# A change to a kernel

A Trainium2 kernel in raw Bass. Each change is traced through the code before it is run; then its result is given, and at the end why.

## The inputs

From the reference program:

~~~python
D_MODEL = 2048
BATCH = 1
SEQ = 256
DEPTH = 2
EXPAND = 2
W_MIX = EXPAND * D_MODEL
W_CONV = W_MIX // 2
CONV_GROUPS = 16
CONV_WIDTH = 3
N_RET_HEADS = 8
W_RET = W_MIX - W_CONV
RET_DV = W_RET // N_RET_HEADS
RET_DK = RET_DV // 2
W_QK = N_RET_HEADS * RET_DK
RET_CHUNK = 128
ROPE_THETA = 10000.0
NORM_EPS = 1e-6
W_IN_SPLITS = (W_CONV, W_CONV, W_CONV, W_CONV, W_QK, W_QK, W_RET, W_RET)
W_IN_TOTAL = sum(W_IN_SPLITS)
kernel_name = "hybrid_shortconv_retention_parallel_heads"
_drawn_inputs = setup_inputs
def setup_inputs(seed: int = 0) -> dict:
    key = jax.random.key(seed)
    ks = jax.random.split(key, 12)
    f32 = jnp.float32
    x = jax.random.normal(ks[0], (BATCH, SEQ, D_MODEL), f32)
    c = jax.random.normal(ks[1], (BATCH, D_MODEL), f32)
    offset = jax.random.randint(ks[2], (BATCH, 1), 0, 1024, dtype=jnp.int32)
    positions = jnp.arange(SEQ, dtype=jnp.int32)[None, :] + offset
    norm_pre = 1.0 + 0.05 * jax.random.normal(ks[3], (DEPTH, D_MODEL), f32)
    norm_post = 1.0 + 0.05 * jax.random.normal(ks[4], (DEPTH, D_MODEL), f32)
    w_ada = 0.1 * D_MODEL ** -0.5 * jax.random.normal(ks[5], (DEPTH, D_MODEL, 3 * D_MODEL), f32)
    b_ada = 0.01 * jax.random.normal(ks[6], (DEPTH, 3 * D_MODEL), f32)
    w_in = D_MODEL ** -0.5 * jax.random.normal(ks[7], (DEPTH, D_MODEL, W_IN_TOTAL), f32)
    conv_w = CONV_WIDTH ** -0.5 * jax.random.normal(ks[8], (DEPTH, CONV_WIDTH, W_CONV), f32)
    gn_gain = 1.0 + 0.05 * jax.random.normal(ks[9], (DEPTH, W_RET), f32)
    w_out = W_MIX ** -0.5 * jax.random.normal(ks[10], (DEPTH, W_MIX, D_MODEL), f32)
    return {"x": x, "c": c, "positions": positions, "norm_pre": norm_pre, "norm_post": norm_post,
            "w_ada": w_ada, "b_ada": b_ada, "w_in": w_in, "conv_w": conv_w,
            "gn_gain": gn_gain, "w_out": w_out}
def setup_inputs(seed=0):
    import zlib
    import numpy as np
    out = dict(_drawn_inputs(seed))
    spreads = {}
    factors = {'norm_pre': 6.423, 'norm_post': 8.0, 'b_ada': 3.971, 'gn_gain': 200.0}
    for name, (base, spread) in spreads.items():
        noise = np.random.default_rng([zlib.crc32(name.encode()), seed]).standard_normal(out[name].shape)
        drawn = base * np.exp(spread * noise) if base else spread * noise
        out[name] = __import__('jax').numpy.asarray(drawn.astype(out[name].dtype))
    for name, factor in factors.items():
        out[name] = (out[name] * factor).astype(out[name].dtype)
    return out
~~~

## The kernel

This version passes the check below. Parts that the changes do not touch are left out, as marked.

~~~python
import math
from contextlib import ExitStack
import numpy as np
import concourse.bass as bass
from concourse import mybir
F32 = mybir.dt.float32
F32R = mybir.dt.float32r
I32 = mybir.dt.int32
ALU = mybir.AluOpType
ACT = mybir.ActivationFunctionType
P = 128
D = 2048
S = 256
LAYERS = 2
KT = D // P
NT = S // P
W_CONV = 2048
HEADS = 8
DK, DV = 128, 256
W_QK = HEADS * DK
CONV_K = 3
EPS = 1e-6
COL_GB, COL_GC, COL_U, COL_G = 0, W_CONV, 2 * W_CONV, 3 * W_CONV
COL_Q = 4 * W_CONV
COL_V = COL_Q + 2 * W_QK
COL_GR = COL_V + HEADS * DV
BLK = 512
TILES = BLK // P
CK = 4
GROUPS = KT // CK
SLOTS = 4
QK, VV, GC, UU, GB, GG, GR = range(7)
BLOCKS = 7
TURNS = 4
CH_TURN = BLOCKS * GROUPS
CH_OUT = (2 * D // (CK * P)) * (D // BLK)
OUT_CH = 2 * D // (CK * P)
CH_LAYER = TURNS * CH_TURN + CH_OUT
POOL_G = 3
SQUARE_ORDER = (0, 1, 3, 2)
LEAD = 4
COL = 32
ADA_START = 8
ADA_TURN = (3, 1)
Z_TURN = 26
Z_OUT = D // P
Z_LAYER = TURNS * Z_TURN + Z_OUT
LO_TURN = 24
LO_LAYER = TURNS * LO_TURN + Z_OUT
PRM_B, PRM_PRE, PRM_POST, PRM_GN, PRM_C, PRM_CW = 0, 96, 128, 160, 192, 208
PRM = 304
def ada_before(layer):
    n = ADA_TURN[layer] * GROUPS
    at = [0] * (CH_TURN + LEAD)
    for i in range(n):
        at[LEAD + 1 + (i * (CH_TURN - LEAD)) // n] += 1
    return at
def mod_points(layer):
    return (GC, GB, GR) if layer == 0 else (GR,)
def build(nc, x, c, positions, norm_pre, norm_post, w_ada, b_ada, w_in, conv_w, gn_gain, w_out,
          consts, decay, out):
    ctx = ExitStack()
    with ctx:
        def sb(name, shape, dt=F32):
            return ctx.enter_context(nc.sbuf_tensor(name, shape, dt))
        def sem(name):
            return ctx.enter_context(nc.semaphore(name))
        xT = sb("xT", [P, KT, S])
        H = sb("H", [P, KT, 2 * S], F32R)
        Y2 = sb("Y2", [P, KT, 2 * S], F32R)
        yr = sb("yr", [P, KT, S])
        stage = sb("stage", [P, SLOTS, CK, BLK])
# ... lines 73 to 76 left out
        bufC = sb("bufC", [P, 4, S])
        cu = sb("cu", [P, 4, S + 2])
        v_sb = sb("v_sb", [P, NT, 2 * DV])
        sg = sb("sg", [P, 4, S])
        p_sb = sb("p_sb", [P, 2, 3 * P])
        lo_sb = sb("lo_sb", [P, 2, S])
        dec = sb("dec", [P, 2, S])
        cos_t = sb("cos_t", [P, S])
        sin_t = sb("sin_t", [P, S])
        acc = sb("acc", [P, BLK])
# ... lines 87 to 94 left out
        c_cols = sb("c_cols", [P, KT, COL])
# ... lines 96 to 105 left out
        Z = [ctx.enter_context(nc.psum_tensor(f"Z{t}", [P, 2 * S], F32)) for t in range(4)]
        SC = [ctx.enter_context(nc.psum_tensor(f"SC{t}", [P, 2 * S], F32)) for t in range(2)]
        IN = [ctx.enter_context(nc.psum_tensor(f"IN{t}", [P, 2 * S], F32)) for t in range(2)]
        s_par = sem("params_loaded")
        s_x = sem("x_loaded")
        s_pos = sem("positions_loaded")
        s_dec = sem("decay_loaded")
        s_stage = [sem(f"stage_loaded{i}") for i in range(SLOTS)]
        s_k = [sem(f"k_columns_loaded{i}") for i in range(GROUPS)]
        s_used = sem("stage_used")
# ... lines 116 to 119 left out
        s_z = sem("z_free")
        s_swap = sem("qk_swapped")
        s_rope = sem("rope_done")
        s_sgr = sem("silu_gr_done")
        s_sc = sem("scores_done")
        s_p = sem("p_done")
        s_in = sem("inner_done")
        s_mv = sem("head_stats_done")
        s_rs = sem("head_rstd_done")
        s_yn = sem("heads_normalised")
        s_tr = sem("heads_transposed")
        s_yr = sem("yret_done")
# ... lines 132 to 139 left out
        s_acc = sem("ada_acc_done")
# ... lines 141 to 156 left out
        s_adapart = sem("ada_chunk_multiplied")
# ... lines 158 to 176 left out
        s_held = {e: sem(f"{e}_held") for e in ("sp", "dve", "pool")}
        block = ctx.enter_context(nc.Block())
        def hold(eng, name):
            eng.sem_inc(s_held[name], 1)
        class Steps:
            def __init__(self, eng, s):
                self.eng, self.s, self.n, self.turn, self.per = eng, s, 0, None, 0
            def then(self, ins):
                ins.then_inc(self.s, 1)
                self.n += 1
                self.last = self.n if self.turn is None else self.n + self.turn * self.per
            def wait(self):
                self.eng.wait_ge(self.s, self.last)
            def loop(self, turn, per):
                self.turn, self.per, self.at = turn, per, self.n
            def end(self, turns):
                assert self.n - self.at == self.per, (self.n - self.at, self.per)
                self.n += self.per * (turns - 1)
                self.turn = None
        def stage_pos(layer, j, w):
            base = ADA_START * GROUPS
            for earlier in range(layer):
                base += TURNS * (CH_TURN + ADA_TURN[earlier] * GROUPS) + CH_OUT
            return base + w + sum(ada_before(layer)[:w + 1]) + j * (CH_TURN + ADA_TURN[layer] * GROUPS)
        def out_pos(layer, nb, w):
            return stage_pos(layer, TURNS, 0) + OUT_CH * nb + w
        def ck(layer, j, w):
            return CH_LAYER * layer + w + j * CH_TURN
        def ck_out(layer, nb, w):
            return CH_LAYER * layer + TURNS * CH_TURN + w + nb * OUT_CH
        def z_at(layer, j, b):
            return 4 + Z_LAYER * layer + 4 * b - (2 if b > VV else 0) + j * Z_TURN
        def zlo_at(layer, j, b):
            return LO_LAYER * layer + 4 * b - (4 if b > VV else 0) + j * LO_TURN
        def z_out(layer, nb):
            return 4 + Z_LAYER * layer + TURNS * Z_TURN + nb * 4
        def zlo_out(layer, nb):
            return LO_LAYER * layer + TURNS * LO_TURN + nb * 4
        def ada_no(layer, j, m):
            return ADA_START + (TURNS * ADA_TURN[0] if layer else 0) + m + j * ADA_TURN[layer]
        def ada_bank(b):
            return SC[1] if b == GC else IN[1]
        def out_banks(g):
            return (Z[0:2], Z[2:4], SC, Z[0:2])[g]
        ADA_WHAT = (((0, 2), (1, 1), (1, 0)), ((1, 2),))
        @block.sync
        def _(sp):
            def load(slot, pos, dst, src, first=False):
                if not first:
                    sp.wait_ge(s_used, pos - SLOTS + 1)
                    hold(sp, "sp")
                sp.dma_start(dst, src).then_inc(s_stage[slot], 16)
            def rows(w, kc):
                return w[kc * CK * P:(kc + 1) * CK * P, :].rearrange("(a p) n -> p a n", p=P)
            sp.dma_start(ident[:, :], consts).then_inc(s_par, 16)
            pr = yr[:, :, :].rearrange("p t s -> p (t s)")
            for l in range(LAYERS):
# ... lines 234 to 239 left out
                sp.dma_start(bufA[48 * l:48 * l + 48, 2, 0:P],
                             conv_w[l, :, :].rearrange("k (r q) -> (k r) q", q=P)).then_inc(s_par, 16)
            sp.dma_start(bufA[96:112, 1, 0:P], c[0, :].rearrange("(r q) -> r q", q=P)).then_inc(s_par, 16)
            pos = 0
            for g in range(GROUPS):
                for part in (1, 0):
                    for kc in range(GROUPS):
                        col = part * D + g * BLK
                        if pos >= SLOTS:
                            sp.wait_ge(s_adapart, pos - SLOTS + 1)
                        load(pos % SLOTS, pos, stage[:, pos % SLOTS, :, :],
                             rows(w_ada[0, :, :], kc)[:, :, col:col + BLK], first=True)
                        if pos == SLOTS - 1:
                            for i in range(NT):
                                sp.dma_start(pr[:, i * D:(i + 1) * D], x[0, i * P:(i + 1) * P, :]).then_inc(s_x, 16)
                        pos += 1
            sp.wait_ge(s_adapart, GROUPS * ADA_START)
            sp.dma_start(dec[:, :, :], decay[0, :, :, :]).then_inc(s_dec, 16)
            for l in range(LAYERS):
                before = ada_before(l)
                with sp.Fori(0, TURNS) as j:
                    slot0 = stage_pos(l, 0, 0) % SLOTS
                    assert slot0 == 0
                    ada = 0
                    for w in range(CH_TURN):
                        for i in range(before[w]):
                            al, part = ADA_WHAT[l][ada // GROUPS]
                            rel = stage_pos(l, 0, w) - before[w] + i
                            p = stage_pos(l, j, w) - before[w] + i
                            load(rel % SLOTS, p, stage[:, rel % SLOTS, :, :],
                                 rows(w_ada[al, :, :], ada % GROUPS)[:, :, bass.ds(j * BLK + part * D, BLK)])
                            ada += 1
                        rel, p = stage_pos(l, 0, w), stage_pos(l, j, w)
                        b, kc = divmod(w, GROUPS)
                        dst = stage[:, rel % SLOTS, :, :]
                        src = rows(w_in[l, :, :], kc)
                        if b == QK:
                            sp.wait_ge(s_used, p - SLOTS + 1)
                            hold(sp, "sp")
                            sp.dma_start(dst[:, :, 0:2 * DK], src[:, :, bass.ds(j * 2 * DK + COL_Q, 2 * DK)])\
                                .then_inc(s_stage[rel % SLOTS], 16)
                            sp.dma_start(dst[:, :, 2 * DK:], src[:, :, bass.ds(j * 2 * DK + COL_Q + W_QK, 2 * DK)])\
                                .then_inc(s_k[kc], 16)
                        else:
                            col = {VV: COL_V, GR: COL_GR, GC: COL_GC, UU: COL_U, GB: COL_GB, GG: COL_G}[b]
                            load(rel % SLOTS, p, dst, src[:, :, bass.ds(j * BLK + col, BLK)])
                        if w == CH_TURN - 4:
                            sp.wait_ge(s_p, 2 * TURNS * l + 2 + 2 * j)
                            hold(sp, "sp")
                            sp.dma_start(dec[:, :, :], decay[bass.ds(j + 1, 1), :, :, :]
                                         .rearrange("o p h s -> p (o h) s")).then_inc(s_dec, 16)
                for kc in range(GROUPS):
                    sp.sem_inc(s_k[kc], 16)
                with sp.Fori(0, D // BLK) as nb:
# ... lines 294 to 296 left out
            for g in range(GROUPS):
                for i in range(NT):
                    sp.wait_ge(s_oc[i], g + 1)
                    sp.dma_start(out[0, i * P:(i + 1) * P, g * BLK:(g + 1) * BLK],
                                 stage[:, i, g, :]).then_inc(s_out, 16)
            sp.wait_ge(s_out, 16 * GROUPS * NT)
        @block.scalar
        def _(act):
            def split(slot, value, w, n, block=GROUPS):
                parity = w % 2
                act.wait_ge(s_stage[slot], value)
                for h in range(2):
                    act.wait_ge(s_pe, 4 * n + (4 if h or w % block == 1 else 2))
                    nc.scalar.copy(w_hi[:, 2 * parity + h, :, :],
                                   stage[:, slot, 2 * h:2 * h + 2, :]).then_inc(s_hi, 1)
            def z_low(pe, t, zlo, z):
                act.wait_ge(s_pe, pe)
                act.wait_ge(s_z, z)
                nc.scalar.copy(lo_sb[:, t % 2, :], Z[t][:, S:2 * S]).then_inc(s_zlo, 1)
            def ada_hi(k):
                act.wait_ge(s_acc, k + 1)
                act.wait_ge(s_mm, k)
                nc.scalar.copy(acc_hi[:, :], acc[:, :]).then_inc(s_ahi, 1)
            def x_squares(base, k):
                for i, g in enumerate(SQUARE_ORDER):
                    if k and g == POOL_G:
                        act.wait_ge(s_xp, k)
                    else:
                        act.wait_ge(s_xn, base + g + 1)
                    if i >= 2:
                        act.wait_ge(s_xsum, KT * k + 4 * (i - 1))
                    nc.scalar.activation((bufA, bufB)[i % 2][:, :, :], xT[:, 4 * g:4 * g + 4, :],
                                         ACT.Square).then_inc(s_xsq, 1)
            def h_hi(l, g):
                for t in range(4):
                    k = 4 * g + t
                    act.wait_ge(s_hf, KT * l + k + 1)
                    nc.scalar.activation(H[:, k, 0:S], (bufA, bufB)[g % 2][:, t, :], ACT.Identity,
                                         bias=mod[:, 48 * l + k:48 * l + k + 1]).then_inc(s_hhi, 1)
            act.dma_start(bufC[:, 0, :].bitcast(I32),
                          positions.rearrange("a s -> (a s)").partition_broadcast(P)).then_inc(s_pos, 16)
            act.wait_ge(s_tpc, 4)
            nc.scalar.activation(c_cols[:, :, 0], prm[:, PRM_C:PRM_C + KT], ACT.Silu).then_inc(s_cs, 1)
            nc.scalar.activation(c_silu[:, :], prm[:, PRM_C:PRM_C + KT], ACT.Silu).then_inc(s_cs, 1)
            for g in range(GROUPS):
                for i in range(2):
                    act.wait_ge(s_tp, 3 + 2 * g + i + 1)
                    nc.scalar.copy(xT[:, 4 * g + 2 * i:4 * g + 2 * i + 2, :],
                                   (SC, IN)[g % 2][i][:, :].rearrange("p (t s) -> p t s", t=2)).then_inc(s_xc, 1)
            act.wait_ge(s_xc, 2 * GROUPS)
            act.sem_inc(s_xn, GROUPS)
            def first_split(l, w):
                p = stage_pos(l, 0, w)
                act.wait_ge(s_k[w], 16 * ((TURNS + 1) * l + 1))
                split(p % SLOTS, 16 * (p // SLOTS + 1), w, ck(l, 0, w))
            x_squares(0, 0)
# ... lines 353 to 355 left out
            act.wait_ge(s_tab, 1)
            nc.scalar.activation(sin_t[:, :], bufC[:, 1, :], ACT.Sin).then_inc(s_sin, 1)
            nc.scalar.activation(cos_t[:, :], bufC[:, 1, :], ACT.Sin, scale=0.5).then_inc(s_sin, 1)
            for g in range(1, GROUPS):
                ada_hi(2 * g)
                ada_hi(2 * g + 1)
                if g == GROUPS - 1:
                    first_split(0, 0)
                h_hi(0, g)
            for l in range(LAYERS):
                before = ada_before(l)
                span = CH_TURN + ADA_TURN[l] * GROUPS
                if l:
                    for g in range(GROUPS):
                        h_hi(l, g)
                for w in range(1 if l == 0 else 2, LEAD):
                    first_split(l, w)
                with act.Fori(0, TURNS) as j:
                    seen = 0
                    for w in range(LEAD, CH_TURN + LEAD):
                        rel = stage_pos(l, 0, w)
                        if w >= CH_TURN:
                            act.wait_ge(s_k[w - CH_TURN], j * 16 + 16 * ((TURNS + 1) * l + 2))
                        split(rel % SLOTS, j * (16 * span // SLOTS) + 16 * (rel // SLOTS + 1), w, ck(l, j, w))
                        seen += before[w]
# ... lines 381 to 383 left out
                        if (b, w % GROUPS) == (GC, 3):
                            act.wait_ge(s_rs, TURNS * l + 1 + j)
                            for q in range(4):
                                ins = nc.scalar.activation(bufC[:, q, :], IN[q // 2][:, (q % 2) * DV:(q % 2 + 1) * DV],
                                                           ACT.Identity, bias=nb4[:, q:q + 1], scale=rs4[:, q:q + 1])
                            ins.then_inc(s_yn, 1)
                        if (b, w % GROUPS) == (GG, 3):
                            act.wait_ge(s_y, TURNS * l + 1 + j)
                            nc.scalar.copy(Y2[:, bass.ds(j * 4, 4), 0:S], bufC[:, :, :]).then_inc(s_yhi, 1)
                        if w % GROUPS:
                            continue
# ... lines 395 to 457 left out
        def _(dve):
            me = Steps(dve, s_vd)
            V = nc.vector
            def split(slot, parity, n, rest=None):
                for h in range(2):
                    dve.wait_ge(s_hi, 2 * n + h + 1)
                    ins = V.tensor_tensor(w_lo[:, 2 * parity + h, :, :], stage[:, slot, 2 * h:2 * h + 2, :],
                                          w_hi[:, 2 * parity + h, :, :].bitcast(F32), ALU.subtract)
                    ins.then_inc(s_lo, 1)
                if rest:
                    rest()
                dve.wait_ge(s_lo, 2 * n + 2)
                used(2 if rest else 1)
# ... lines 471 to 484 left out
            def ada_low(k):
                dve.wait_ge(s_ahi, k + 1)
                V.tensor_tensor(acc_lo[:, :], acc[:, :], acc_hi[:, :].bitcast(F32), ALU.subtract).then_inc(s_alo, 1)
            def used(count=1):
                dve.sem_inc(s_used, count)
            def mods(k, col, bank):
                dve.wait_ge(s_mm, k + 1)
                V.tensor_tensor(mod[:, bass.ds(col, 4)], ada_bank(bank)[:, 0:8:2], prm[:, bass.ds(col, 4)], ALU.add)\
                    .then_inc(s_mod, 1)
            def z_out_of(t, zlo, dst):
                dve.wait_ge(s_zlo, zlo)
                V.tensor_tensor(dst, Z[t][:, 0:S], lo_sb[:, t % 2, :], ALU.add).then_inc(s_z, 1)
            def rstd(k, bank):
                by_token = diag.rearrange("p (i q) -> p i q", i=NT)
                every = ident[:, 0:P].rearrange("p (o q) -> p o q", o=1).broadcast_to([P, NT, P])
                me.then(V.tensor_tensor(by_token, bank[:, 0:S].rearrange("p (i q) -> p i q", i=NT), every, ALU.mult))
                me.wait()
                me.then(V.tensor_reduce(var2[:, :], by_token, mybir.AxisListType.X, ALU.add))
                me.wait()
                me.then(V.tensor_scalar(var2[:, :], var2[:, :], 1.0 / D, EPS, ALU.mult, ALU.add))
                me.wait()
                dve.sem_inc(s_var, 1)
                dve.wait_ge(s_pow, k)
                for i in range(NT):
                    ins = V.tensor_scalar(diag[:, i * P:(i + 1) * P], ident[:, 0:P], rs2[:, i:i + 1], None, ALU.mult)
                ins.then_inc(s_diag, 1)
                dve.wait_ge(s_rt, k)
            def spread(bank):
                return bank[:, S:2 * S].rearrange("p (o s) -> p o s", o=1).broadcast_to([P, 4, S])
            def h_scale(l, g):
                gains = ga[:, 4 * g:4 * g + 4]
                me.then(V.scalar_tensor_tensor(gains, mod[:, 48 * l + KT + 4 * g:48 * l + KT + 4 * g + 4],
                                               1.0, prm[:, PRM_PRE + KT * l + 4 * g:PRM_PRE + KT * l + 4 * g + 4],
                                               ALU.add, ALU.mult))
                me.wait()
                for t in range(4):
                    k = 4 * g + t
                    V.scalar_tensor_tensor((bufA, bufB)[g % 2][:, t, :], xT[:, k, :], ga[:, k:k + 1], SC[0][:, S:2 * S],
                                           ALU.mult, ALU.mult).then_inc(s_hf, 1)
            def h_low(l, g):
                for t in range(4):
                    k = 4 * g + t
                    dve.wait_ge(s_hhi, KT * l + k + 1)
                    V.scalar_tensor_tensor(H[:, k, S:2 * S], (bufA, bufB)[g % 2][:, t, :], mod[:, 48 * l + k:48 * l + k + 1],
                                           H[:, k, 0:S].bitcast(F32), ALU.add, ALU.subtract).then_inc(s_h, 1)
# ... lines 530 to 546 left out
            for k in range(ADA_START):
                g, part = k // 2, 1 - k % 2
                dve.wait_ge(s_adapart, GROUPS * (k + 1))
                V.tensor_copy(acc[:, :], Z[2 + k % 2][:, :]).then_inc(s_acc, 1)
                ada_low(k)
                mods(k, KT * part + 4 * g, 1)
                if k == 1:
                    dve.wait_ge(s_xsum, KT)
                    rstd(1, SC[0])
                if k == ADA_START - 1:
                    split(stage_pos(0, 0, 0) % SLOTS, 0, ck(0, 0, 0))
                if part == 0:
                    dve.wait_ge(s_mod, k + 1)
                    h_scale(0, g)
                    h_low(0, g)
            for l in range(LAYERS):
                yhi0 = l * (TURNS + GROUPS)
                before = ada_before(l)
                span = CH_TURN + ADA_TURN[l] * GROUPS
                for w in range(1 if l == 0 else 2, LEAD):
                    split(stage_pos(l, 0, w) % SLOTS, w % 2, ck(l, 0, w))
                with dve.Fori(0, TURNS) as j:
                    me.loop(j, PER_TURN[l])
                    seen = 0
# ... lines 571 to 647 left out
                def out_block(nb, first=False, last=False):
                    for w in range(LEAD if first else 1, OUT_CH + (0 if last and l == LAYERS - 1 else 1)):
                        split(w % SLOTS, w % 2, ck_out(l, nb, w))
                        if first and w < LEAD + GROUPS:
                            q = 4 * (w - LEAD)
                            dve.wait_ge(s_yhi, yhi0 + TURNS + w - LEAD + 1)
                            V.tensor_tensor(H[:, q:q + 4, S:2 * S], yr[:, q:q + 4, :],
                                            H[:, q:q + 4, 0:S].bitcast(F32), ALU.subtract).then_inc(s_hr, 1)
                    for t in range(TILES):
                        z_out_of(t, zlo_out(l, nb) + t + 1,
                                 yr[:, bass.ds(nb * 4 + t, 1), :].rearrange("p o s -> p (o s)"))
# ... lines 659 to 687 left out
        def _(pool):
            me = Steps(pool, s_pd)
            G = nc.gpsimd
            def step(ins):
                me.then(ins)
                me.wait()
            def rstd(k):
                pool.wait_ge(s_var, k)
                G.tensor_tensor(rs2[:, :], var2[:, :], mhalf[:, 0:NT], ALU.pow).then_inc(s_pow, 1)
# ... lines 697 to 723 left out
            def all4(t):
                return t[:, :].rearrange("p (o s) -> p o s", o=1).broadcast_to([P, 4, S])
# ... lines 726 to 766 left out
        def _(pe):
            T = nc.tensor
            I = ident[:, 0:P]
            def order(tiles, last):
                if last:
                    return [(t, a) for t in range(tiles) for a in range(CK)]
                return [(t, 2 * h + a) for h in range(2) for t in range(tiles) for a in range(2)]
            def chunk(parity, n, kc, rhs, z, nk=GROUPS, h=None):
                for t, a in order(TILES, kc == nk - 1):
                    if kc == 0 and a == 0:
                        pe.wait_ge(s_z, z(t))
                    if t == 0 and a % 2 == 0:
                        pe.wait_ge(s_lo, 2 * n + a // 2 + 1)
                        if h is not None:
                            pe.wait_ge(s_h, h + CK * kc + a + 2)
                    wh = w_hi[:, 2 * parity + a // 2, a % 2, t * P:(t + 1) * P]
                    wl = w_lo[:, 2 * parity + a // 2, a % 2, t * P:(t + 1) * P]
                    act = rhs(CK * kc + a)
                    start = kc == 0 and a == 0
                    stop = kc == nk - 1 and a == CK - 1
                    if start:
                        T.matmul(Z[t][:, :], wh, act, start=True, stop=False)
                    ins = T.matmul(Z[t][:, 0:S], wl, act[:, 0:S], start=False, stop=False)
                    if not start:
                        ins = T.matmul(Z[t][:, :], wh, act, start=False, stop=stop)
                    if kc == nk - 1 and a == CK - 1:
                        ins.then_inc(s_pe, 1)
                    elif kc < nk - 1 and a % 2 and t == TILES - 1:
                        ins.then_inc(s_pe, 2)
            def v_chunk(parity, n, kc, z):
                for i, a in order(NT, kc == GROUPS - 1):
                    if kc == 0 and a == 0:
                        pe.wait_ge(s_z, z(i))
                    if i == 0 and a % 2 == 0:
                        pe.wait_ge(s_lo, 2 * n + a // 2 + 1)
                    wh = w_hi[:, 2 * parity + a // 2, a % 2, :]
                    wl = w_lo[:, 2 * parity + a // 2, a % 2, :]
                    hh = H[:, CK * kc + a, i * P:(i + 1) * P]
                    hl = H[:, CK * kc + a, S + i * P:S + (i + 1) * P]
                    T.matmul(Z[i][:, :], hh, wh, start=kc == 0 and a == 0, stop=False)
                    T.matmul(Z[i][:, :], hh, wl, start=False, stop=False)
                    ins = T.matmul(Z[i][:, :], hl, wh, start=False,
                                   stop=kc == GROUPS - 1 and a == CK - 1)
                    if kc == GROUPS - 1 and a == CK - 1:
                        ins.then_inc(s_pe, 2)
                    elif kc < GROUPS - 1 and a % 2 and i == NT - 1:
                        ins.then_inc(s_pe, 2)
            def ada_sum(k, b):
                pe.wait_ge(s_alo, k + 1)
                for t in range(TILES):
                    T.matmul(ada_bank(b)[:, 2 * t:2 * t + 2], acc_hi[:, t * P:(t + 1) * P], ones_r[:, :], start=True, stop=False)
                    ins = T.matmul(ada_bank(b)[:, 2 * t:2 * t + 2], acc_lo[:, t * P:(t + 1) * P], ones_r[:, :], start=False, stop=True)
                ins.then_inc(s_mm, 1)
            def spread(k, banks):
                pe.wait_ge(s_diag, k)
                for bank, done in zip(banks, (s_rt, s_rt2)):
                    T.matmul(bank[:, S:2 * S], ones[:, :], diag, start=True, stop=True).then_inc(done, 1)
            def keep_clock(n):
                for _ in range(n):
                    T.matmul(Z[0][:, 0:P], ones[:, :], ones[:, :], start=True, stop=True)
            def x_sum(k):
                for g in range(GROUPS):
                    pe.wait_ge(s_xsq, GROUPS * k + g + 1)
                    for t in range(4):
                        T.matmul(SC[0][:, 0:S], ones[:, :], (bufA, bufB)[g % 2][:, t, :], start=g == 0 and t == 0,
                                 stop=g == 3 and t == 3).then_inc(s_xsum, 1)
# ... lines 833 to 835 left out
            def x_transposes():
                pe.wait_ge(s_x, 32)
                rows = yr[:, :, :].rearrange("p t s -> p (t s)")
                for g in range(GROUPS):
# ... lines 840 to 845 left out
                                ins = T.transpose((SC, IN)[g % 2][i][:, q * S + tok * P:q * S + (tok + 1) * P],
                                                  rows[:, col:col + P], I)
                        ins.then_inc(s_tp, 1)
            pe.sem_inc(s_pe, 8)
            pe.wait_ge(s_tpc, 5)
            pe.wait_ge(s_cs, 2)
            for k in range(ADA_START):
                if k >= 2:
                    pe.wait_ge(s_acc, k - 1)
                for kc in range(GROUPS):
                    pe.wait_ge(s_stage[kc], 16 * (k + 1))
                    for a in range(CK):
                        ins = T.matmul(Z[2 + k % 2][COL * a:COL * (a + 1), :], c_cols[:, CK * kc + a, :], stage[:, kc, a, :],
                                       start=kc == 0, stop=kc == GROUPS - 1)
                    ins.then_inc(s_adapart, 1)
                    if (k, kc) == (3, 0):
                        spread(1, SC[:1])
# ... lines 863 to 867 left out
                    if k > 1:
                        pe.wait_ge(s_mod, k - 1)
                    ada_sum(k - 1, GR)
            pe.wait_ge(s_mod, ADA_START - 1)
            ada_sum(ADA_START - 1, GR)
            for l in range(LAYERS):
                with nc.Fori(0, TURNS, engines=(mybir.EngineType.PE,), hint_back_edge=True) as j:
                    for b in range(BLOCKS):
                        pb = b - 1 if b else GR
                        z0 = z_at(l, j, b) - (2 if pb == VV else 4)
                        for kc in range(GROUPS):
                            w = GROUPS * b + kc
                            z = lambda t: z0 + min(t + 1, 2 if pb == VV else 4)
                            if b == VV:
                                v_chunk(w % 2, ck(l, j, w), kc, z)
                            else:
                                chunk(w % 2, ck(l, j, w), kc, lambda k: H[:, k, :], z, h=KT * l if b == QK else None)
                        if b == VV:
                            pe.wait_ge(s_rope, TURNS * l + 1 + j)
                            pe.wait_ge(s_yr, 4 * TURNS * l + 4 + 4 * j)
                            for h in range(2):
                                q, k = bufC[:, h, :], bufC[:, 2 + h, :]
                                T.matmul(SC[h][:, 0:S], k[:, 0:P], q, start=True, stop=True)
                                T.matmul(SC[h][:, S:S + P], k[:, P:S], q[:, P:S], start=True, stop=True).then_inc(s_sc, 1)
                        if b == GC:
                            for h in range(2):
                                pe.wait_ge(s_p, 2 * TURNS * l + h + 1 + 2 * j)
                                pe.wait_ge(s_z, z_at(l, j, GC))
                                v0, v1 = (v_sb[:, i, h * DV:(h + 1) * DV] for i in range(NT))
                                T.matmul(IN[h][:, 0:DV], p_sb[:, h, 0:P], v0, start=True, stop=True)
                                T.matmul(IN[h][:, DV:2 * DV], p_sb[:, h, P:2 * P], v0, start=True, stop=False)
                                T.matmul(IN[h][:, DV:2 * DV], p_sb[:, h, 2 * P:3 * P], v1, start=False, stop=True)\
                                    .then_inc(s_in, 1)
                        if b == UU:
                            pe.wait_ge(s_yn, TURNS * l + 1 + j)
                            for h in range(2):
                                for e in range(2):
                                    for i in range(NT):
                                        ins = T.transpose(SC[h][:, e * S + i * P:e * S + (i + 1) * P],
                                                          bufC[:, 2 * h + i, e * P:(e + 1) * P], I)
                                ins.then_inc(s_tr, 1)
                        if b in mod_points(l):
                            ada_sum(ada_no(l, j, mod_points(l).index(b)), b)
                def src(k):
                    return Y2[:, k, :] if k < KT else H[:, k - KT, :]
                for nb in range(D // BLK):
                    if nb == 1:
                        pe.wait_ge(s_mod, ada_no(l, TURNS, 0))
                    for w in range(OUT_CH):
                        if nb == 0:
# ... lines 918 to 921 left out
                        chunk(w % 2, ck_out(l, nb, w), w, src, lambda t: z_out(l, nb) - 4 + t + 1, nk=OUT_CH)
                pe.wait_ge(s_opre, (D // BLK - 1) * (l + 1))
                for t in range(2):
                    T.matmul(IN[0][:, 0:S], ones[:, :], bufB[:, t, :], start=t == 0, stop=False)
# ... lines 926 to 949 left out
PER_TURN = [ADA_TURN[l] * GROUPS * CK + 4 + (CONV_K - 1) * TILES for l in range(LAYERS)]
FRONT = 3
CONV_STEPS = ((UU, 2), (GB, 0), (GB, 2))
# ... lines 953 to 961 left out
    dec = np.where(diff[None] >= 0, gamma[:, None, None] ** np.maximum(diff, 0)[None], 0.0) * DK ** -0.5
    dec = dec.reshape(TURNS, 2, P, S).transpose(0, 2, 1, 3)
    dec = np.concatenate([dec, dec[:1]])
    return cst, np.ascontiguousarray(dec.astype(np.float32))
_INS = ["x", "c", "positions", "norm_pre", "norm_post", "w_ada", "b_ada", "w_in", "conv_w", "gn_gain", "w_out"]
def kernel(**inputs):
# ... lines 968 to 971 left out
    for name in _INS:
        a = np.ascontiguousarray(inputs[name])
        arrays[f"in_{name}"] = a
        args.append(nc.dram_tensor(f"in_{name}", a.shape, mybir.dt.from_np(a.dtype), kind="ExternalInput").ap())
    for name, a in zip(("consts", "decay"), constants()):
        arrays[name] = a
        args.append(nc.dram_tensor(name, a.shape, F32, kind="ExternalInput").ap())
    args.append(nc.dram_tensor("out", (1, S, D), F32, kind="ExternalOutput").ap())
# ... lines 980 to 983 left out
~~~

## The check

Each version is built for the chip and then run in the instruction-level simulator with its race detector on. The run must end, and the outputs must be finite and agree with the reference within bounds. A version can fail by a data race, a semaphore race, a deadlock, NaN or inf, wrong values, a read of memory that it has not written, or a refusal by the build. The simulator fills memory that was never written with NaN and refuses most reads of bytes that still belong to an earlier tile. The race detector takes semaphore waits and drains, with what follows from them, as order. Queue order serves between TensorE's matmuls and transposes, except in the row-tile case below; on another engine it does not order a compute instruction's write after an earlier compute instruction's read, whatever the distance. It also counts as data races, when nothing orders them, two engines on one PSUM bank and 32-partition quadrant, reads included; two matmuls from different row tiles of one tiling mode into one bank and quadrant; and two Pool instructions in which different Q7 cores both read or both write the same 16 partitions, the cores being counted from each operand's start partition. A wait on an engine's compute instruction covers its earlier compute instructions. Most reads of SBUF or PSUM bytes last written under another tensor's name are refused, padding included.

## Change 1, to the kernel above

~~~diff
--- before.py
+++ after.py
@@ -198,6 +198,10 @@
             for earlier in range(layer):
                 base += TURNS * (CH_TURN + ADA_TURN[earlier] * GROUPS) + CH_OUT
             return base + w + sum(ada_before(layer)[:w + 1]) + j * (CH_TURN + ADA_TURN[layer] * GROUPS)
+        def start_pos(w):
+            return GROUPS * (ADA_START - LEAD + 1) + w * (GROUPS + 1)
+        def start_ada_pos(k, kc):
+            return GROUPS * k + kc + max(0, k - (ADA_START - LEAD))
         def out_pos(layer, nb, w):
             return stage_pos(layer, TURNS, 0) + OUT_CH * nb + w
         def ck(layer, j, w):
@@ -214,6 +218,8 @@
             return LO_LAYER * layer + TURNS * LO_TURN + nb * 4
         def ada_no(layer, j, m):
             return ADA_START + (TURNS * ADA_TURN[0] if layer else 0) + m + j * ADA_TURN[layer]
+        def row_bank(k):
+            return Z[2 + k] if k < 2 else (IN[0], SC[1])[k % 2]
         def ada_bank(b):
             return SC[1] if b == GC else IN[1]
         def out_banks(g):
@@ -240,54 +246,68 @@
                 sp.dma_start(bufA[48 * l:48 * l + 48, 2, 0:P],
                              conv_w[l, :, :].rearrange("k (r q) -> (k r) q", q=P)).then_inc(s_par, 16)
             sp.dma_start(bufA[96:112, 1, 0:P], c[0, :].rearrange("(r q) -> r q", q=P)).then_inc(s_par, 16)
+            def load_qk(l, j, kc, slot):
+                dst, src = stage[:, slot, :, :], rows(w_in[l, :, :], kc)
+                sp.dma_start(dst[:, :, 0:2 * DK], src[:, :, bass.ds(j * 2 * DK + COL_Q, 2 * DK)])\
+                    .then_inc(s_stage[slot], 16)
+                sp.dma_start(dst[:, :, 2 * DK:], src[:, :, bass.ds(j * 2 * DK + COL_Q + W_QK, 2 * DK)])\
+                    .then_inc(s_k[kc], 16)
             pos = 0
-            for g in range(GROUPS):
-                for part in (1, 0):
-                    for kc in range(GROUPS):
+            for k in range(ADA_START):
+                g, part = k // 2, 1 - k % 2
+                for kc in range(GROUPS + (1 if k >= ADA_START - LEAD else 0)):
+                    first_w = k - (ADA_START - LEAD)
+                    if pos >= SLOTS:
+                        if pos - SLOTS in [start_pos(w) for w in range(LEAD)]:
+                            sp.wait_ge(s_used, GROUPS * ADA_START + first_w)
+                        else:
+                            old = pos - SLOTS - sum(start_pos(w) < pos - SLOTS for w in range(LEAD))
+                            sp.wait_ge(s_adapart, old + 1)
+                    if kc == GROUPS:
+                        assert pos == start_pos(first_w)
+                        load_qk(0, 0, first_w, pos % SLOTS)
+                    else:
+                        assert pos == start_ada_pos(k, kc)
                         col = part * D + g * BLK
-                        if pos >= SLOTS:
-                            sp.wait_ge(s_adapart, pos - SLOTS + 1)
                         load(pos % SLOTS, pos, stage[:, pos % SLOTS, :, :],
                              rows(w_ada[0, :, :], kc)[:, :, col:col + BLK], first=True)
-                        if pos == SLOTS - 1:
-                            for i in range(NT):
-                                sp.dma_start(pr[:, i * D:(i + 1) * D], x[0, i * P:(i + 1) * P, :]).then_inc(s_x, 16)
-                        pos += 1
+                    if pos == SLOTS - 1:
+                        for i in range(NT):
+                            sp.dma_start(pr[:, i * D:(i + 1) * D], x[0, i * P:(i + 1) * P, :]).then_inc(s_x, 16)
+                    pos += 1
             sp.wait_ge(s_adapart, GROUPS * ADA_START)
             sp.dma_start(dec[:, :, :], decay[0, :, :, :]).then_inc(s_dec, 16)
+            def turn(l, j, first=0):
+                before = ada_before(l)
+                ada = 0
+                for w in range(first, CH_TURN):
+                    for i in range(before[w]):
+                        al, part = ADA_WHAT[l][ada // GROUPS]
+                        rel = stage_pos(l, 0, w) - before[w] + i
+                        p = stage_pos(l, j, w) - before[w] + i
+                        load(rel % SLOTS, p, stage[:, rel % SLOTS, :, :],
+                             rows(w_ada[al, :, :], ada % GROUPS)[:, :, bass.ds(j * BLK + part * D, BLK)])
+                        ada += 1
+                    slot, p = stage_pos(l, 0, w) % SLOTS, stage_pos(l, j, w)
+                    b, kc = divmod(w, GROUPS)
+                    if b == QK:
+                        sp.wait_ge(s_used, p - SLOTS + 1)
+                        hold(sp, "sp")
+                        load_qk(l, j, kc, slot)
+                    else:
+                        col = {VV: COL_V, GR: COL_GR, GC: COL_GC, UU: COL_U, GB: COL_GB, GG: COL_G}[b]
+                        load(slot, p, stage[:, slot, :, :],
+                             rows(w_in[l, :, :], kc)[:, :, bass.ds(j * BLK + col, BLK)])
+                    if w == CH_TURN - 4:
+                        sp.wait_ge(s_p, 2 * TURNS * l + 2 + 2 * j)
+                        hold(sp, "sp")
+                        sp.dma_start(dec[:, :, :], decay[bass.ds(j + 1, 1), :, :, :]
+                                     .rearrange("o p h s -> p (o h) s")).then_inc(s_dec, 16)
             for l in range(LAYERS):
-                before = ada_before(l)
-                with sp.Fori(0, TURNS) as j:
-                    slot0 = stage_pos(l, 0, 0) % SLOTS
-                    assert slot0 == 0
-                    ada = 0
-                    for w in range(CH_TURN):
-                        for i in range(before[w]):
-                            al, part = ADA_WHAT[l][ada // GROUPS]
-                            rel = stage_pos(l, 0, w) - before[w] + i
-                            p = stage_pos(l, j, w) - before[w] + i
-                            load(rel % SLOTS, p, stage[:, rel % SLOTS, :, :],
-                                 rows(w_ada[al, :, :], ada % GROUPS)[:, :, bass.ds(j * BLK + part * D, BLK)])
-                            ada += 1
-                        rel, p = stage_pos(l, 0, w), stage_pos(l, j, w)
-                        b, kc = divmod(w, GROUPS)
-                        dst = stage[:, rel % SLOTS, :, :]
-                        src = rows(w_in[l, :, :], kc)
-                        if b == QK:
-                            sp.wait_ge(s_used, p - SLOTS + 1)
-                            hold(sp, "sp")
-                            sp.dma_start(dst[:, :, 0:2 * DK], src[:, :, bass.ds(j * 2 * DK + COL_Q, 2 * DK)])\
-                                .then_inc(s_stage[rel % SLOTS], 16)
-                            sp.dma_start(dst[:, :, 2 * DK:], src[:, :, bass.ds(j * 2 * DK + COL_Q + W_QK, 2 * DK)])\
-                                .then_inc(s_k[kc], 16)
-                        else:
-                            col = {VV: COL_V, GR: COL_GR, GC: COL_GC, UU: COL_U, GB: COL_GB, GG: COL_G}[b]
-                            load(rel % SLOTS, p, dst, src[:, :, bass.ds(j * BLK + col, BLK)])
-                        if w == CH_TURN - 4:
-                            sp.wait_ge(s_p, 2 * TURNS * l + 2 + 2 * j)
-                            hold(sp, "sp")
-                            sp.dma_start(dec[:, :, :], decay[bass.ds(j + 1, 1), :, :, :]
-                                         .rearrange("o p h s -> p (o h) s")).then_inc(s_dec, 16)
+                if l == 0:
+                    turn(0, 0, first=LEAD)
+                with sp.Fori(1 if l == 0 else 0, TURNS) as j:
+                    turn(l, j)
                 for kc in range(GROUPS):
                     sp.sem_inc(s_k[kc], 16)
                 with sp.Fori(0, D // BLK) as nb:
@@ -346,7 +366,7 @@
             act.wait_ge(s_xc, 2 * GROUPS)
             act.sem_inc(s_xn, GROUPS)
             def first_split(l, w):
-                p = stage_pos(l, 0, w)
+                p = stage_pos(l, 0, w) if l else start_pos(w)
                 act.wait_ge(s_k[w], 16 * ((TURNS + 1) * l + 1))
                 split(p % SLOTS, 16 * (p // SLOTS + 1), w, ck(l, 0, w))
             x_squares(0, 0)
@@ -356,19 +376,19 @@
             act.wait_ge(s_tab, 1)
             nc.scalar.activation(sin_t[:, :], bufC[:, 1, :], ACT.Sin).then_inc(s_sin, 1)
             nc.scalar.activation(cos_t[:, :], bufC[:, 1, :], ACT.Sin, scale=0.5).then_inc(s_sin, 1)
-            for g in range(1, GROUPS):
-                ada_hi(2 * g)
-                ada_hi(2 * g + 1)
-                if g == GROUPS - 1:
-                    first_split(0, 0)
-                h_hi(0, g)
+            for k in range(2, ADA_START):
+                ada_hi(k)
+                if ADA_START - LEAD <= k < ADA_START - 1:
+                    first_split(0, k - (ADA_START - LEAD))
+                if k % 2:
+                    h_hi(0, k // 2)
             for l in range(LAYERS):
                 before = ada_before(l)
                 span = CH_TURN + ADA_TURN[l] * GROUPS
                 if l:
                     for g in range(GROUPS):
                         h_hi(l, g)
-                for w in range(1 if l == 0 else 2, LEAD):
+                for w in range(LEAD - 1 if l == 0 else 2, LEAD):
                     first_split(l, w)
                 with act.Fori(0, TURNS) as j:
                     seen = 0
@@ -547,14 +567,15 @@
             for k in range(ADA_START):
                 g, part = k // 2, 1 - k % 2
                 dve.wait_ge(s_adapart, GROUPS * (k + 1))
-                V.tensor_copy(acc[:, :], Z[2 + k % 2][:, :]).then_inc(s_acc, 1)
+                V.tensor_copy(acc[:, :], row_bank(k)[:, :]).then_inc(s_acc, 1)
                 ada_low(k)
+                if ADA_START - LEAD <= k < ADA_START - 1:
+                    w = k - (ADA_START - LEAD)
+                    split(start_pos(w) % SLOTS, w % 2, ck(0, 0, w))
                 mods(k, KT * part + 4 * g, 1)
                 if k == 1:
                     dve.wait_ge(s_xsum, KT)
                     rstd(1, SC[0])
-                if k == ADA_START - 1:
-                    split(stage_pos(0, 0, 0) % SLOTS, 0, ck(0, 0, 0))
                 if part == 0:
                     dve.wait_ge(s_mod, k + 1)
                     h_scale(0, g)
@@ -563,8 +584,8 @@
                 yhi0 = l * (TURNS + GROUPS)
                 before = ada_before(l)
                 span = CH_TURN + ADA_TURN[l] * GROUPS
-                for w in range(1 if l == 0 else 2, LEAD):
-                    split(stage_pos(l, 0, w) % SLOTS, w % 2, ck(l, 0, w))
+                for w in range(LEAD - 1 if l == 0 else 2, LEAD):
+                    split((stage_pos(l, 0, w) if l else start_pos(w)) % SLOTS, w % 2, ck(l, 0, w))
                 with dve.Fori(0, TURNS) as j:
                     me.loop(j, PER_TURN[l])
                     seen = 0
@@ -846,6 +867,43 @@
                                 ins = T.transpose((SC, IN)[g % 2][i][:, q * S + tok * P:q * S + (tok + 1) * P],
                                                   rows[:, col:col + P], I)
                         ins.then_inc(s_tp, 1)
+            def turn(l, j, first=0):
+                for b in range(BLOCKS):
+                    pb = b - 1 if b else GR
+                    z0 = z_at(l, j, b) - (2 if pb == VV else 4)
+                    for kc in range(first if b == QK else 0, GROUPS):
+                        w = GROUPS * b + kc
+                        z = lambda t: z0 + min(t + 1, 2 if pb == VV else 4)
+                        if b == VV:
+                            v_chunk(w % 2, ck(l, j, w), kc, z)
+                        else:
+                            chunk(w % 2, ck(l, j, w), kc, lambda k: H[:, k, :], z, h=KT * l if b == QK else None)
+                    if b == VV:
+                        pe.wait_ge(s_rope, TURNS * l + 1 + j)
+                        pe.wait_ge(s_yr, 4 * TURNS * l + 4 + 4 * j)
+                        for h in range(2):
+                            q, k = bufC[:, h, :], bufC[:, 2 + h, :]
+                            T.matmul(SC[h][:, 0:S], k[:, 0:P], q, start=True, stop=True)
+                            T.matmul(SC[h][:, S:S + P], k[:, P:S], q[:, P:S], start=True, stop=True).then_inc(s_sc, 1)
+                    if b == GC:
+                        for h in range(2):
+                            pe.wait_ge(s_p, 2 * TURNS * l + h + 1 + 2 * j)
+                            pe.wait_ge(s_z, z_at(l, j, GC))
+                            v0, v1 = (v_sb[:, i, h * DV:(h + 1) * DV] for i in range(NT))
+                            T.matmul(IN[h][:, 0:DV], p_sb[:, h, 0:P], v0, start=True, stop=True)
+                            T.matmul(IN[h][:, DV:2 * DV], p_sb[:, h, P:2 * P], v0, start=True, stop=False)
+                            T.matmul(IN[h][:, DV:2 * DV], p_sb[:, h, 2 * P:3 * P], v1, start=False, stop=True)\
+                                .then_inc(s_in, 1)
+                    if b == UU:
+                        pe.wait_ge(s_yn, TURNS * l + 1 + j)
+                        for h in range(2):
+                            for e in range(2):
+                                for i in range(NT):
+                                    ins = T.transpose(SC[h][:, e * S + i * P:e * S + (i + 1) * P],
+                                                      bufC[:, 2 * h + i, e * P:(e + 1) * P], I)
+                            ins.then_inc(s_tr, 1)
+                    if b in mod_points(l):
+                        ada_sum(ada_no(l, j, mod_points(l).index(b)), b)
             pe.sem_inc(s_pe, 8)
             pe.wait_ge(s_tpc, 5)
             pe.wait_ge(s_cs, 2)
@@ -853,9 +911,10 @@
                 if k >= 2:
                     pe.wait_ge(s_acc, k - 1)
                 for kc in range(GROUPS):
-                    pe.wait_ge(s_stage[kc], 16 * (k + 1))
+                    slot, turns_of_ring = start_ada_pos(k, kc) % SLOTS, start_ada_pos(k, kc) // SLOTS
+                    pe.wait_ge(s_stage[slot], 16 * (turns_of_ring + 1))
                     for a in range(CK):
-                        ins = T.matmul(Z[2 + k % 2][COL * a:COL * (a + 1), :], c_cols[:, CK * kc + a, :], stage[:, kc, a, :],
+                        ins = T.matmul(row_bank(k)[COL * a:COL * (a + 1), :], c_cols[:, CK * kc + a, :], stage[:, slot, a, :],
                                        start=kc == 0, stop=kc == GROUPS - 1)
                     ins.then_inc(s_adapart, 1)
                     if (k, kc) == (3, 0):
@@ -868,46 +927,16 @@
                     if k > 1:
                         pe.wait_ge(s_mod, k - 1)
                     ada_sum(k - 1, GR)
+                if ADA_START - LEAD <= k < ADA_START - 1:
+                    w = k - (ADA_START - LEAD)
+                    chunk(w % 2, ck(0, 0, w), w, lambda k: H[:, k, :], lambda t: t + 1, h=0)
             pe.wait_ge(s_mod, ADA_START - 1)
             ada_sum(ADA_START - 1, GR)
             for l in range(LAYERS):
-                with nc.Fori(0, TURNS, engines=(mybir.EngineType.PE,), hint_back_edge=True) as j:
-                    for b in range(BLOCKS):
-                        pb = b - 1 if b else GR
-                        z0 = z_at(l, j, b) - (2 if pb == VV else 4)
-                        for kc in range(GROUPS):
-                            w = GROUPS * b + kc
-                            z = lambda t: z0 + min(t + 1, 2 if pb == VV else 4)
-                            if b == VV:
-                                v_chunk(w % 2, ck(l, j, w), kc, z)
-                            else:
-                                chunk(w % 2, ck(l, j, w), kc, lambda k: H[:, k, :], z, h=KT * l if b == QK else None)
-                        if b == VV:
-                            pe.wait_ge(s_rope, TURNS * l + 1 + j)
-                            pe.wait_ge(s_yr, 4 * TURNS * l + 4 + 4 * j)
-                            for h in range(2):
-                                q, k = bufC[:, h, :], bufC[:, 2 + h, :]
-                                T.matmul(SC[h][:, 0:S], k[:, 0:P], q, start=True, stop=True)
-                                T.matmul(SC[h][:, S:S + P], k[:, P:S], q[:, P:S], start=True, stop=True).then_inc(s_sc, 1)
-                        if b == GC:
-                            for h in range(2):
-                                pe.wait_ge(s_p, 2 * TURNS * l + h + 1 + 2 * j)
-                                pe.wait_ge(s_z, z_at(l, j, GC))
-                                v0, v1 = (v_sb[:, i, h * DV:(h + 1) * DV] for i in range(NT))
-                                T.matmul(IN[h][:, 0:DV], p_sb[:, h, 0:P], v0, start=True, stop=True)
-                                T.matmul(IN[h][:, DV:2 * DV], p_sb[:, h, P:2 * P], v0, start=True, stop=False)
-                                T.matmul(IN[h][:, DV:2 * DV], p_sb[:, h, 2 * P:3 * P], v1, start=False, stop=True)\
-                                    .then_inc(s_in, 1)
-                        if b == UU:
-                            pe.wait_ge(s_yn, TURNS * l + 1 + j)
-                            for h in range(2):
-                                for e in range(2):
-                                    for i in range(NT):
-                                        ins = T.transpose(SC[h][:, e * S + i * P:e * S + (i + 1) * P],
-                                                          bufC[:, 2 * h + i, e * P:(e + 1) * P], I)
-                                ins.then_inc(s_tr, 1)
-                        if b in mod_points(l):
-                            ada_sum(ada_no(l, j, mod_points(l).index(b)), b)
+                if l == 0:
+                    turn(0, 0, first=LEAD - 1)
+                with nc.Fori(1 if l == 0 else 0, TURNS, engines=(mybir.EngineType.PE,), hint_back_edge=True) as j:
+                    turn(l, j)
                 def src(k):
                     return Y2[:, k, :] if k < KT else H[:, k - KT, :]
                 for nb in range(D // BLK):
~~~

### Trace

1. Hunks in order.
- `start_pos`, `start_ada_pos` and `row_bank` are new helpers.
- SP: the start loop gains QK chunks w=0..3 in `stage`. `load_qk` and `turn` are factored out, turn (0,0) starts at w=4, and the layer 0 Fori starts at 1.
- ACT: `first_split(0, 0..2)` moves into k=4..6. w=3 stays after the loop.
- DVE: the acc copy reads `row_bank(k)`. Splits w=0..2 sit between `ada_low` and `mods`, and w=3 comes after.
- PE: `turn` is factored out, row sums go to `row_bank`, chunks w=0..2 run at k=4..6, then comes `turn(0,0,first=3)`, then Fori from 1.

2. Positions. `start_pos` gives 20, 25, 30, 35. `start_ada_pos` gives k=4: 16..19, k=5: 21..24, k=6: 26..29, k=7: 31..34. The SP counter reaches 20 at (k=4, kc=4), so both asserts hold. The total is 36, and `stage_pos(0,0,4)` = 32+4+0 = 36. The rings meet exactly, and later slots and layers keep their numbers.

3. Does SP overwrite a slot still in use?
- pos 20: old 16, waits `s_adapart` 17, correct.
- pos 24: old 20 is w=0, first_w=1, waits `s_used` 33.
- pos 25: old 21, less one, waits 21. The ada index of (5,0) is 20, correct.
- pos 29 waits `s_used` 34. pos 30: 26−2=24, waits 25, correct.
- pos 34 waits `s_used` 35. pos 35: 31−3=28, waits 29, correct.
- pos 36..38 replace ada chunks covered by `s_adapart` 32. pos 39 waits `s_used` 36, which is w=3.

`used()` follows a wait on `s_lo` 2n+2. DVE reached that through `s_hi`, so the ACT read is covered too.

4. Where does the base of 32 in `s_used` come from? The printed DVE start loop has no such increment, nor does anything between it and the Fori. The old pos 32 needed 29 before any turn could proceed. It is therefore given in an omitted early line, most likely before the loop. The new wait for 33 comes earlier than the old ones, and nothing printed contradicts it.

5. Stage and k-column counts. Each position adds 16 to its slot. ACT waits slot 0 at 96, slot 1 at 112, slot 2 at 128, slot 3 at 144, which is 16*(p//4+1). PE uses the same formula. `s_k[w]` gets 16 at the start, three more loads from j=1..3, and the `sem_inc`: 80 per layer as before. The first in-loop wait (32) is met by j=1's load. These agree.

6. Is `row_bank` safe against earlier users? k=2 writes IN[0], where ACT read x transposes. ACT performs all xT copies and `x_squares(0, 0)` before any `ada_hi`, since even `ada_hi(0)` can only lie in the three omitted lines after the squares. PE's `ada_sum(0)` at k=1 waits `s_alo` 1, which follows `s_ahi` 1. PE's k=2 matmuls come later on the same queue, so the copies are over. SC[1] at k=3 is covered likewise. The spread and the DVE reads at that time are on SC[0], and `ada_sum` and `mods` are on IN[1]: other banks.

7. Reuse of the two banks. k=4 writes IN[0] after `s_acc` 3, which includes the k=2 copy. k=5, 6, 7 wait 4, 5, 6 and cover k=3, 4, 5. Later, SC[1] at VV and IN[0] at GC come after `ada_sum(7)`, whose `s_alo` 8 follows the last copy. Each quadrant starts its own group with `start=kc == 0` and ends it before the next use.

8. Z banks. The first chunk at k=4 follows `s_acc` 3, so the DVE reads of Z[2] and Z[3] for k=0,1 are done. `lambda t: t + 1` equals the old z0=0 plus min(t+1,4). The accumulation then stays open through k=4..7. Do visible PE instructions in between touch Z? Row sums now use IN[0]/SC[1] and `ada_sum` uses IN[1]. `keep_clock` writes Z[0], but no printed call falls there. Five lines after the spread are omitted and cannot be judged. The x transposes and x sum must lie by k=1, because `x_squares` needs the sums before `ada_hi(0)`.

9. Does the interleaving deadlock? At k=4:
- PE finishes the adapart counts, waits `s_mod` 3, does `ada_sum(3)`, then waits `s_lo` 1.
- ACT `ada_hi(4)` needs `s_acc` 5 and `s_mm` 4, both available. It then splits w=0 with `s_pe` 2 and 4 against an initial 8.
- DVE `ada_low(4)` and split w=0 give `s_used` 33, then `mods(4)` waits `s_mm` 5.
- PE runs chunk 0 (`s_h` 2, 4, met by `h_low(0,0)` at k=1), proceeds to k=5, gets pos 24 and issues `ada_sum(4)`.

If the split had followed `mods`, pos 24 would have waited on itself. The printed order avoids that.

10. k=5: `ada_hi(5)` needs `s_mm` 5, issued before chunk 1. Split 1 needs `s_pe` 8. Chunk 1 needs `s_h` up to 8, from DVE k=3. ACT `h_hi(0,2)` waits for DVE k=5 after `mods(5)`, which needs `ada_sum(5)` at PE k=6. That needs pos 29, hence `s_used` 34, already given by split 1. k=6: split 2 needs `s_pe` 10, 12; chunk 0 left 12. Chunk 2 needs `s_h` 12, from `h_low(0,2)`. k=7: pos 34 needs 35, given. `ada_sum(6)` needs `s_mod` 6, given. `mods(6)` follows, then `ada_sum(7)` and `mods(7)`. Split 3 needs `s_pe` 14, 16, left by chunk 1. No cycle.

11. Write-after-read on ACT and DVE. `acc` is rewritten after `mods(k)` waited `s_mm` k+1, behind `s_alo`, so `ada_low`'s read is covered. `w_hi` parity 0 is rewritten for w=2 after `s_pe` 10/12, and `w_lo` follows through `s_hi`. An aliased `diag` is last read by PE at (3,0), and ACT's first `w_hi` write follows `s_mm` 4. bufA/bufB reuse is separated by the `me.wait()` in `h_scale`.

12. Unrolled turns. SP `turn(0,0,first=LEAD)` skips w=0..3, where `before` is 0 (12 ada chunks at w=5,7..27), so `ada` starts correctly at 0. It waits `s_p` 2 at w=24 and loads decay[1]. PE `turn(0,0,first=3)` does w=3 with `stop` and `s_pe` increments, then b=1..6. Loops from 1 use j=1..3 in unchanged formulas, and ACT and DVE still run j=0..3. `bass.ds` with a Python int is already used by `mods`. The startup loads omit `hold`; no printed line waits on `s_held`.

13. Weighing. No printed line gives a fault. The riskiest access is the k=2 write of IN[0] after ACT's transposed reads, closed by `pe.wait_ge(s_alo, k + 1)` in `ada_sum(0)`. Next is the open group in Z across k=4..7, guarded by `row_bank`. The remaining doubt is in omitted start lines (the base of `s_used`, `keep_clock`). The forecast is that the version passes.

Verdict before the run: it passes the check (chance of passing: 83 in 100).

### Result

The version passed the check.

## Why change 1 passed

A near version failed with a data race:

~~~text
RaceCondition: Single-core race (core 0)
READ(stage) without proper synchronization with prior op WRITE(stage) that updates stage_loaded0 to 112, but this READ only waited on stage_loaded0 >= 96. The prior op is SDMA packets on HWDGE queue of SP (qSPDynamicHW) engines 0,1,2,3,4,5,6,7,8,9,10,11,12,13,14,15 (#39 on engine 0).
Prior Instruction I-112 :  SP DMACopy wait:S[stage_used]>=33 out=[dt.float32@stage_set:[[8192, 128], [512, 4], [1, 512]]] in=[dt.float32@in_w_ada_set+9438208:[[6144, 128], [786432, 4], [1, 512]]] queue=qSPDynamicHW mode=Copy oob_is_err=True cce_op=AluOpType.bypass single_packet=False ant_dge_precooked=True  update:S[stage_loaded0]+=16
[cut]
~~~

From that version to this one:

~~~diff
--- before.py
+++ after.py
@@ -201,4 +201,6 @@
         def start_pos(w):
             return GROUPS * (ADA_START - LEAD + 1) + w * (GROUPS + 1)
+        def start_ada_pos(k, kc):
+            return GROUPS * k + kc + max(0, k - (ADA_START - LEAD))
         def out_pos(layer, nb, w):
             return stage_pos(layer, TURNS, 0) + OUT_CH * nb + w
@@ -266,4 +268,5 @@
                         load_qk(0, 0, first_w, pos % SLOTS)
                     else:
+                        assert pos == start_ada_pos(k, kc)
                         col = part * D + g * BLK
                         load(pos % SLOTS, pos, stage[:, pos % SLOTS, :, :],
@@ -909,7 +912,8 @@
                     pe.wait_ge(s_acc, k - 1)
                 for kc in range(GROUPS):
-                    pe.wait_ge(s_stage[kc], 16 * (k + 1))
+                    slot, turns_of_ring = start_ada_pos(k, kc) % SLOTS, start_ada_pos(k, kc) // SLOTS
+                    pe.wait_ge(s_stage[slot], 16 * (turns_of_ring + 1))
                     for a in range(CK):
-                        ins = T.matmul(row_bank(k)[COL * a:COL * (a + 1), :], c_cols[:, CK * kc + a, :], stage[:, kc, a, :],
+                        ins = T.matmul(row_bank(k)[COL * a:COL * (a + 1), :], c_cols[:, CK * kc + a, :], stage[:, slot, a, :],
                                        start=kc == 0, stop=kc == GROUPS - 1)
                     ins.then_inc(s_adapart, 1)
~~~

The change puts QK chunks at ring positions 20, 25, 30 and 35, so row chunks no longer sit in slot `kc`. For k=5 they occupy 21..24, slots 1, 2, 3, 0. The kernel stays right because PE takes slot and count from `start_ada_pos(k, kc)`: (5,0) is position 21, slot 1, count 16*(21//4+1) = 96, and (5,3) is position 24, slot 0, count 112.

The near version kept `pe.wait_ge(s_stage[kc], 16 * (k + 1))` and `stage[:, kc, a, :]`. At (5,0) that waits `stage_loaded0` >= 96 and reads slot 0, which holds position 20, the first QK chunk. The prior write, I-112, raises `stage_loaded0` to 112. Its offset 9438208 is 3*512*6144 + 1024, thus row chunk 3 of k=5 (g=2, part 0), position 24. It waits only for `stage_used` >= 33, which the w=0 split gives and which says nothing of that PE read. The message does not name the reader; PE at (5,0) is the likely one, since the printed ACT and DVE uses of position 20 precede that count.

The deciding rule is the message's: the wait on a slot's semaphore must match the load being read, and a later load must be ordered after the read. By the code, the near version would also multiply wrong bytes; its message reports only the race. Before the change the ring held four row chunks per k, so slot `kc` and count 16*(k+1) were exact.

On a chip. No chip run of this version is shown, and a pass in the simulator leaves that open.

The trace in hindsight. The forecast was right. Steps 2 and 5 decided it: the positions 16..19, 21..24, 26..29, 31..34 and "PE uses the same formula" are what the near version lacked. Step 5 did not test the old `kc` indexing, and step 13 named the IN[0] write as riskiest instead. Step 4 guessed where the 32 in `s_used` comes from; the pass settles that it suffices. Steps 6 and 8 rested on left-out lines for the place of `ada_hi(0)`, the x transposes and `keep_clock`, and step 11 on the unseen definition of `diag`; the pass shows no fault there in the simulator.

To carry over. When extra chunks are interleaved into a shared load ring, recompute for each existing reader both the slot it reads and the semaphore count it waits for, since an index that equalled the slot only by regular spacing no longer does.
